# Two transformer blocks: recurrence, latent attention, pooling, cross-attention, routed experts

A Trainium2 kernel in Tile, and a series of changes to it. Each change is traced through the code, then its result is given.

The kernel builds a Python list of steps and parts, and `run` walks it in order, partly inside a manual schedule, with semaphores generated from the recorded reads and writes. Dense products use split operands (`mm3`) accumulated in PSUM tiles of tags `acc` and `pt`, four slots each. `after_x` stores the hidden state permuted in `xs`, so that column `k * 128 + p` carries feature `8p + k`, as a high and a low part. `route` counts tokens per expert and ranks the experts; `gather`, `gu`, `act`, `dn` and `scatter` then run two or four experts per round, adding into the four `acc[t, c]` tiles that `residual` opens. After the region closes, `overflow` handles experts that received more tokens than their slots under a runtime condition.

## The inputs

The reference program's inputs, by name, type and shape:

~~~text
x: float32 [1, 256, 1024]
p: float32 [1, 1, 256, 256]
g_mix: float32 [1, 1024]
w_in: float32 [1, 1024, 5632]
conv_w: float32 [1, 4, 1024]
conv_b: float32 [1, 1024]
w_rg: float32 [1, 16, 64, 64]
b_rg: float32 [1, 1024]
w_ig: float32 [1, 16, 64, 64]
b_ig: float32 [1, 1024]
lru_lambda: float32 [1, 1024]
w_rnn_proj: float32 [1, 1024, 1024]
q_gain: float32 [1, 64]
k_gain: float32 [1, 64]
sinks: float32 [1, 16]
w_attn_proj: float32 [1, 1024, 1024]
w_out: float32 [1, 1024, 1024]
g_mlp: float32 [1, 1024]
w_up: float32 [1, 1024, 4096]
w_down: float32 [1, 4096, 1024]
g_ple: float32 [1, 1024]
w_ple_gate: float32 [1, 1024, 1024]
w_ple_proj: float32 [1, 256, 1024]
mem_2: float32 [1, 256, 1024]
positions_2: int32 [1, 256]
mix_norm_g_2: float32 [1, 1024]
w_in_2: float32 [1, 1024, 3232]
q_norm_g_2: float32 [1, 384]
w_q_up_2: float32 [1, 384, 768]
kv_norm_g_2: float32 [1, 256]
w_kv_up_2: float32 [1, 256, 1024]
w_attn_branch_2: float32 [1, 512, 1024]
pool_w_2: float32 [1, 4, 128, 128]
pool_scale_2: float32 [1, 512]
w_pool_branch_2: float32 [1, 512, 1024]
w_mix_out_2: float32 [1, 1024, 1024]
xattn_norm_g_2: float32 [1, 1024]
mem_norm_g_2: float32 [1, 1024]
w_xq_2: float32 [1, 1024, 1024]
w_xkv_2: float32 [1, 1024, 2048]
w_xo_2: float32 [1, 1024, 1024]
ffn_norm_g_2: float32 [1, 1024]
w_router_group_2: float32 [1, 1024, 4]
b_router_group_2: float32 [1, 4]
w_router_expert_2: float32 [1, 1024, 32]
b_router_expert_2: float32 [1, 32]
w_exp_gate_2: float32 [1, 32, 1024, 256]
w_exp_up_2: float32 [1, 32, 1024, 256]
w_exp_down_2: float32 [1, 32, 256, 1024]
final_norm_g_2: float32 [1024]
~~~

## The kernel

This version passes the check below. Parts that the changes do not touch are left out, as marked.

~~~python
import math
from contextlib import ExitStack
import numpy as np
import concourse.bass as bass
import concourse.tile as tile
from concourse import mybir
from concourse._compat import with_exitstack
from concourse.masks import make_identity
F32 = mybir.dt.float32
F32R = mybir.dt.float32r
BF16 = mybir.dt.bfloat16
I32 = mybir.dt.int32
AF = mybir.ActivationFunctionType
ALU = mybir.AluOpType
AX = mybir.AxisListType
PS = bass.MemoryType.PSUM
S = 256
D = 1024
P = 128
EPS = 1e-6
NEG = -1.0e30
E = 32
FIXED, WIDE = 6, 8
ROUNDS = WIDE // 2 + (E - WIDE) // 4
BATCHES = ROUNDS // 2
_ROWS = [("g_mix", 8), ("conv_w", 32), ("conv_b", 8), ("b_rg", 8), ("b_ig", 8), ("lru_lambda", 8),
         ("g_mlp", 8), ("g_ple", 8),
         ("mix_norm_g_2", 8), ("q_norm_g_2", 3), ("kv_norm_g_2", 2), ("pool_scale_2", 4),
         ("xattn_norm_g_2", 8), ("mem_norm_g_2", 8), ("ffn_norm_g_2", 8), ("ffn_cols", 8)]
_SPLIT_ROW = 88
_FREE = [("q_gain", 64), ("k_gain", 64), ("sinks", 16), ("b_router_group_2", 4), ("b_router_expert_2", 32),
         ("inv_freq", 16)]
_WEIGHTS = ["w_in", "w_rg", "w_ig", "w_rnn_proj", "w_attn_proj", "w_out", "w_up", "w_down", "w_ple_gate",
            "w_ple_proj", "w_in_2", "w_q_up_2", "w_kv_up_2", "w_attn_branch_2", "pool_w_2", "w_pool_branch_2",
            "w_mix_out_2", "w_xq_2", "w_xkv_2", "w_xo_2", "w_exp_gate_2", "w_exp_up_2", "w_exp_down_2"]
def _offsets(items):
    out, o = {}, 0
    for name, n in items:
        out[name] = (o, n)
        o += n
    return out, o
ROW, N_ROW = _offsets(_ROWS)
FREE, N_FREE = _offsets(_FREE)
class Raw:
    def __init__(self, load, kind=None):
        self.load, self.kind, self.uses, self.tile = load, kind, 0, None
        self.ready = lambda: True
class Part:
    def __init__(self, pieces, shape, fn):
        self.pieces, self.shape, self.fn, self.hl = pieces, shape, fn, None
class State:
    def __init__(self, net, kt=8, early=False):
        self.net, self.kt, self.t = net, kt, {}
        self.new = net.early if early else net.act
        self.ss, self.r, self.rh = {}, {}, {}
    def _tile(self, i, j):
        if (i, j) not in self.t:
            self.t[i, j] = self.new([P, min(4, self.kt - 4 * j), S], F32R, name="st")
        return self.t[i, j]
    def v(self, i, kt, t=None, n=None):
        x = self._tile(i, kt // 4)
        c = slice(None) if t is None else slice(t * P, (t + 1) * P)
        return x[:, kt % 4, c] if n is None else x[:, kt % 4:kt % 4 + n, c]
class _Late:
    def __init__(self, get):
        self.get = get
    def v(self, *args):
        return self.get().v(*args)
class Net:
    BIG = (7, 3)
    LEAD = 2
    LANES = 3
    FAST = 18
    def __init__(self, ctx, tc, a, out, dbg=None):
        self.ctx, self.tc, self.nc, self.a, self.out, self.dbg = ctx, tc, tc.nc, a, out, dbg
        pool = lambda **k: ctx.enter_context(tc.tile_pool(**k))
# ... lines 77 to 82 left out
        self.ep = self.early_ctx.enter_context(tc.tile_pool(name="early", bufs=1))
# ... lines 84 to 87 left out
    def act(self, shape, dt=F32, name="a"):
        n = 2 if dt == BF16 else 4
        for d in shape[1:]:
            n *= d
        tag, bufs = ("b", 10) if n <= 1024 else ("c", 8) if n <= 2048 else ("a", 22)
        return self.ap.tile(list(shape), dt, name=name, tag=tag, bufs=bufs)
    def early(self, shape, dt=F32, name="e"):
        return self.ep.tile(list(shape), dt, name=name, tag="e", bufs=6)
    def end_early(self):
        self.early_ctx.close()
        self.wp2 = self.ctx.enter_context(self.tc.tile_pool(name="weights2", bufs=1))
    def small(self, shape, dt=F32, name="s"):
        return self.sp.tile(list(shape), dt, name=name, tag="s", bufs=40)
    def accp(self, shape=(P, 512)):
        return self.pp.tile(list(shape), F32, name="acc", tag="acc", bufs=4)
    def pt(self, shape=(P, 512)):
        return self.pp.tile(list(shape), F32, name="pt", tag="pt", bufs=4)
    def dump(self, name, ap, dt=F32):
        if self.dbg is None or name not in self.dbg:
            return
        nc = self.nc
        t = nc.dram_tensor(f"dbg_{name}", list(ap.shape), dt, kind="ExternalOutput").ap()
        nc.scalar.dma_start(t, ap)
    def step(self, fn):
        self.items.append(fn)
    def part(self, pieces, shape, fn):
        for raw, _, _ in pieces:
            if raw.uses == 0 and not raw.kind:
                self.raws.append(raw)
            raw.uses += 1
        self.items.append(Part(pieces, shape, fn))
    def rawpart(self, raws, fn):
        self.part([(r, None, None) for r in raws], None, fn)
    def later(self, n, fn):
        self.deferred.append([n + 1, fn])
    def flush(self):
        while self.deferred:
            self.deferred.pop(0)[1]()
    def manual(self, engines=None):
        self.region = ExitStack()
        self.region.enter_context(self.tc.manual_schedule(engines=engines))
    def background(self, gen):
        self.queue.append(gen)
        return gen
    def advance(self):
        while len(self.lanes) < self.LANES and self.queue:
            self.lanes.append(self.queue.pop(0))
        for g in list(self.lanes):
            if next(g, self) is self:
                self.lanes.remove(g)
    def join(self):
        self.flush()
        while self.lanes or self.queue:
            self.advance()
    def until(self, gens):
        self.flush()
        while any(g in self.lanes or g in self.queue for g in gens):
            self.advance()
    def big(self, shape, dt, name, second=False):
        if second:
            return self.wp2.tile(list(shape), dt, name=name, tag="big2", bufs=self.BIG[1])
        return self.wp.tile(list(shape), dt, name=name, tag="big", bufs=self.BIG[0])
# ... lines 150 to 170 left out
    def _used(self, raw):
        raw.uses -= 1
        if raw.uses == 0:
            self.live[raw.slot] -= 1 + (raw.slot == "small")
# ... lines 175 to 181 left out
    def run(self):
        self.nload, self.live = 0, {"big": 0, "big2": 0, "small": 0}
        self.reserved = self.LEAD + 2
        self._loads()
        parts = [p for p in self.items if isinstance(p, Part) and p.shape is not None]
        ahead, done = 0, 0
        for it in self.items:
# ... lines 189 to 195 left out
            else:
                while ahead < len(parts) and ahead <= done + min(self.LEAD, done + 1):
                    self._split(parts[ahead])
                    ahead += 1
# ... lines 200 to 215 left out
    def split(self, src, h, l):
        self.nc.scalar.copy(h, src)
        self.nc.vector.tensor_sub(l, src, h.bitcast(F32))
    def trans_gain(self, src, k0, n, gcol=None):
# ... lines 220 to 222 left out
        if gcol is None:
            return p
        x = self.act([P, n, P], name="xg")
        self.nc.vector.tensor_tensor(x, p, gcol[:, k0:k0 + n, None].to_broadcast([P, n, P]), op=ALU.mult)
        return x
    def trans_split(self, srcs, st, k0, n, gcol=None):
        xs = [(t, self.trans_gain(src, k0, n, gcol)) for t, src in srcs]
        for t, x in xs:
            self.split(x, st.v(0, k0, t, n), st.v(1, k0, t, n))
# ... lines 232 to 234 left out
            def first(tile):
                self.nc.sync.dma_start(tile[:, 0:2, 0:n], src[:, 0:2])
                self.load_x(0, 1)
                self.nc.sync.dma_start(tile[:, 2:4, 0:n], src[:, 2:4])
                self.load_x(1, 0, 1)
            return Raw(first)
        return Raw(lambda tile: self.nc.sync.dma_start(tile[:, 0:nk, 0:n], src))
    def mm3(self, acc, xh, xl, wh, wl, start, stop):
        mm = self.nc.tensor.matmul
        mm(acc, xh, wh, start=start, stop=False)
        mm(acc, xl, wh, start=False, stop=False)
        mm(acc, xh, wl, start=False, stop=stop)
# ... lines 247 to 267 left out
            def fn(h, l, b=b):
                acc = (space or self.accp)()[:, 0:S]
                for k in range(KT):
                    self.mm3(acc, h[:, k, :], l[:, k, :], st.v(0, k), st.v(1, k), k == 0, k == KT - 1)
                evac(b, acc)
            self.part([(r, lambda x, k0=k0, b=b: x[:, 0:min(4, KT - k0), b * P:(b + 1) * P],
                        lambda x, k0=k0: x[:, k0:k0 + min(4, KT - k0), :]) for k0, r in rs], [P, KT, P], fn)
    def power(self, ss, n, scale=1.0):
# ... lines 276 to 280 left out
        return r
    def sumsq(self, src, n, junk=None):
        ss = self.small([P, 1])
        if junk is None:
            junk = self.act([P, n], name="junk")
        self.nc.scalar.activation(junk, src, AF.Square, accum_out=ss)
        return ss
    def rstd(self, src, n):
        return self.power(self.sumsq(src, n), n)
    def col(self, name, i=0, n=None):
        o, m = ROW[name]
        n = m if n is None else n
        return self.cols[:, o + i:o + i + n]
    def bc(self, name):
        o, m = FREE[name]
        return self.free[:, o:o + m]
# ... lines 297 to 314 left out
            def ev(t, acc, c=c):
                s = self.X[t][:, c * 512:(c + 1) * 512]
                v.scalar_tensor_tensor(s, acc, factor, s, op0=ALU.mult, op1=ALU.add)
                if t == 1:
                    self.after(c, st_next, gname)
# ... lines 320 to 331 left out
                    def trans():
                        self.trans_split([(u, G[gi, u][:, cs]) for u in range(2)], merged, 4 * c, 4)
# ... lines 334 to 337 left out
            def ev(t, acc, c=c):
                if c == 0:
                    G[gi, t] = self.act([P, D], name="gate")
                self.nc.scalar.activation(G[gi, t][:, c * 512:(c + 1) * 512], acc, AF.Tanh, scale=st.rh[t])
# ... lines 342 to 402 left out
    def setup(self):
# ... lines 404 to 412 left out
        self.ident = cp.tile([P, P], F32, name="ident")
        make_identity(nc, self.ident)
        self.mhalf = cp.tile([P, 16], F32, name="mhalf")
        nc.gpsimd.memset(self.mhalf, -0.5)
        self.cols = cp.tile([P, N_ROW], F32, name="cols")
        def turn(i, r0, n):
            p = self.pt((P, P))
            nc.tensor.transpose(p[:, 0:n], rows[0:n, i, :], self.ident[0:n, 0:n])
            nc.vector.tensor_copy(self.cols[:, r0:r0 + n], p[:, 0:n])
        turn(0, 0, _SPLIT_ROW)
        self.later(1, lambda: turn(1, _SPLIT_ROW, N_ROW - _SPLIT_ROW))
    def load_x(self, c, *ts):
        cs = slice(c * 512, (c + 1) * 512)
        for t in ts:
            self.nc.sync.dma_start(self.X[t][:, cs], self.a["x"][0, t * P:(t + 1) * P, cs])
    def setup1(self):
        nc, a, cp = self.nc, self.a, self.cp
        self.free = cp.tile([P, N_FREE], F32, name="free")
        nc.scalar.dma_start(self.free, a["free"][None, :].broadcast_to([P, N_FREE]))
        self.cs = []
        for t in range(2):
            c = cp.tile([P, 64], F32, name=f"cs{t}")
# ... lines 435 to 437 left out
        for t in range(2):
            r = {}
            for n, g in (("q", self.bc("q_gain")), ("k", self.bc("k_gain"))):
                tb = cp.tile([P, 4, 32], F32, name=f"rope{n}{t}")
# ... lines 442 to 448 left out
        self.identb = cp.tile([P, P], BF16, name="identb")
        nc.gpsimd.tensor_copy(self.identb, self.ident)
        self.mask_band = cp.tile([P, 2, P], BF16, name="mask_band")
        self.mask_chunk = cp.tile([P, 2, P], BF16, name="mask_chunk")
# ... lines 453 to 471 left out
    def later_steps(self):
        yield
        yield from self.setup2()
        yield
        self.setup3()
    def lru_consts(self):
# ... lines 478 to 499 left out
        self.hc = cp.tile([P, 8], F32, name="hc")
        v.tensor_scalar(self.hc, s, -4.0, None, op0=ALU.mult)
        self.hb = {}
        for n in ("b_rg", "b_ig"):
            t = cp.tile([P, 8], F32, name="hb" + n)
# ... lines 505 to 511 left out
        def first():
            self.split(x0, st.v(0, 0, 0, 4), st.v(1, 0, 0, 4))
            self.trans_split([(1, part(0, 1))], st, 0, 4, g)
# ... lines 515 to 527 left out
        def more():
            self.setup1()
            self.lanes.insert(0, self.setup_steps())
# ... lines 531 to 540 left out
    def block1(self):
# ... lines 542 to 546 left out
        KV, Q = {}, {}
# ... lines 548 to 567 left out
        G = {}
# ... lines 569 to 592 left out
    def mark(self, name):
        for t in range(2):
            self.step(lambda t=t: self.dump(f"{name}_{t}", self.X[t]))
# ... lines 596 to 610 left out
            def gate():
                for n, bn, k in (("w_rg", "b_rg", "r"), ("w_ig", "b_ig", "i")):
                    p = self.pt()[:, 0:S]
                    nc.tensor.matmul(p, self.wbd[n][:, j, :], x, start=True, stop=True)
                    nc.scalar.activation(r[k][:, b, :], p, AF.Tanh, scale=0.5, bias=self.hb[bn][:, j:j + 1])
# ... lines 616 to 696 left out
        def heads(gk):
            qs = self.act([P, 4, 2, 64], F32R, name="qs")
            self.split(qr[:, 4 * gk:4 * gk + 4, :], qs[:, :, 0, :], qs[:, :, 1, :])
            return qs
# ... lines 701 to 715 left out
            def ahead(gk=gk):
                if gk < 3:
                    nxt["qs"] = heads(gk + 1)
            yield
            def scores(s, i, gk=gk, qT=qT):
                nc.tensor.matmul(s, self.identb, self.mask_band[:, 1 - t:2, :], start=True, stop=False)
                nc.tensor.matmul(s, qT[:, i, :], self.kT[0][:, gk, 0:nk], start=False, stop=False)
                nc.tensor.matmul(s, qT[:, i, :], self.kT[1][:, gk, 0:nk], start=False, stop=True)
# ... lines 724 to 729 left out
            def out(o, gk=gk):
                self.split(o, st_a.v(0, 2 * gk, t, 2), st_a.v(1, 2 * gk, t, 2))
# ... lines 732 to 734 left out
    def mlp(self, st, st_next):
# ... lines 736 to 749 left out
        def down(hb):
            for c in range(2):
                raw = self.rawload(a["w_down"][0], hb * 4, 4, c * 512, 512)
                for q in range(2):
                    def fn(h, l, c=c, q=q):
                        for t in range(2):
                            if hb == 0 and q == 0:
                                acc[t, c] = self.accp()
                            ts = slice(t * P, (t + 1) * P)
                            for i in range(2):
                                b = 2 * q + i
                                self.mm3(acc[t, c], hid[hb][0][:, b, ts], hid[hb][1][:, b, ts], h[:, i, :], l[:, i, :],
                                         hb == 0 and b == 0, hb == 7 and b == 3)
                        if hb == 7 and q == 1:
                            for t in range(2):
                                s = self.X[t][:, c * 512:(c + 1) * 512]
# ... lines 766 to 781 left out
    def embed(self, c):
        def ev(t, acc):
            self.E_[t, c] = self.act([P, 512], name="e")
            self.nc.scalar.copy(self.E_[t, c], acc)
        self.gemm(_Late(lambda: self.st_p), 2, self.a["w_ple_proj"][0], c * 512, 512, ev)
    def ple(self, st, st_next):
        nc, a = self.nc, self.a
        v = nc.vector
        E_ = self.E_
# ... lines 791 to 801 left out
    def setup2(self):
        nc, cp, v = self.nc, self.cp, self.nc.vector
        self.rope2 = []
        for t in range(2):
# ... lines 806 to 813 left out
            c1 = 6.28125
            c2 = float(np.uint32(np.float32(2.0 * math.pi - c1).view(np.uint32) & np.uint32(0xFFFFF000)).view(np.float32))
            c3 = 2.0 * math.pi - c1 - c2
            for c in (c1, c2, c3):
                v.scalar_tensor_tensor(ang, k, -c, ang, op0=ALU.mult, op1=ALU.add)
            yield
            cs = cp.tile([P, 2, 16], F32, name=f"rope2_{t}")
            lim = float(np.nextafter(np.float32(math.pi), np.float32(0)))
            for i, off in ((0, math.pi / 2), (1, 0.0)):
                x, w = self.small([P, 16]), self.small([P, 16])
# ... lines 824 to 826 left out
                v.tensor_scalar(x, x, lim, -lim, op0=ALU.min, op1=ALU.max)
                nc.scalar.activation(cs[:, i, :], x, AF.Sin)
            self.rope2.append(cs)
    def block2(self, st):
        nc, a = self.nc, self.a
# ... lines 832 to 836 left out
        def ev_q(t, acc):
            lat[t] = self.act([P, 384], name="qlat")
            nc.scalar.mul(lat[t], acc, st.r[t])
        def ev_k(t, acc):
            klat[t] = self.act([P, 288], name="kvlat")
            nc.scalar.mul(klat[t], acc, st.r[t])
            g1.append(self.background(self.mla_lat(t, lat, klat, kr, st_q, st_kv)))
        def ev_u(t, acc):
            U[t] = self.act([P, 512], name="u")
            nc.scalar.mul(U[t], acc, st.r[t])
            if t == 1:
                self.background(self.pool(U, st_po))
# ... lines 849 to 873 left out
        G = {}
# ... lines 875 to 885 left out
        def keys(c):
            def ev(b, acc):
                self.split(acc, st_mk.v(0, 4 * c + b), st_mk.v(1, 4 * c + b))
            self.gemm_fm(self.st_mem, 8, a["w_xkv_2"][0], c * 512, 512, ev)
# ... lines 890 to 892 left out
            def ev(b, acc, c=c):
                self.split(acc, st_xq.v(0, 4 * c + b), st_xq.v(1, 4 * c + b))
# ... lines 895 to 901 left out
            def ev(t, acc, c=c):
                if c == 0:
                    V[t] = self.act([P, D], name="mv")
                nc.scalar.copy(V[t][:, c * 512:(c + 1) * 512], acc)
# ... lines 906 to 916 left out
        def slots(n):
            self.small_slots = n
        def more():
            slots(8)
            self.later(5, lambda: slots(10))
            self.manual()
        self.step(more)
        self.xs, self.lgp = {}, {}
        for c in range(2):
            def ev(t, acc, c=c):
                x = self.X[t][:, c * 512:(c + 1) * 512]
                nc.vector.tensor_tensor(x, acc, x, op=ALU.add)
                if t == 1:
                    self.later(1, lambda: self.after_x(c))
            self.gemm(st_o, 8, a["w_xo_2"][0], c * 512, 512, ev)
        self.mark("h2")
    def after_x(self, c):
        nc, v = self.nc, self.nc.vector
        cs = slice(c * 512, (c + 1) * 512)
        if c == 0:
            self.rf = self.cp.tile([P, 2], F32, name="rf")
            for t in range(2):
                self.xs[t] = [self.act([P, D], F32R, name="xs") for _ in range(2)]
        ps = [self.pt((P, 4, P)) for _ in range(2)]
        for t in range(2):
            for i in range(4):
                nc.tensor.transpose(ps[t][:, i, :], self.X[t][:, c * 512 + i * P:c * 512 + (i + 1) * P], self.ident)
        xT = [self.act([P, 4, P], name="xT") for _ in range(2)]
        sq = lambda t: self.sumsq(self.X[t][:, cs], 512)
        ss = [sq(0)]
        nc.scalar.copy(xT[0], ps[0])
        v.tensor_copy(xT[1], ps[1])
        ss.append(sq(1))
        ms = self.small([P, 2])
        for t in range(2):
            if c == 0:
                self.lgp[t] = self.pt()[:, 0:40]
            for i in range(4):
                k = 4 * c + i
                nc.tensor.matmul(self.lgp[t], xT[t][:, i, :], self.wr[:, k, :], start=k == 0, stop=k == 7)
            v.tensor_scalar(ms[:, t:t + 1], ss[t], 1.0 / D, self.ss[:, t:t + 1] if c else EPS, op0=ALU.mult, op1=ALU.add)
        self.ss = ms
        if c:
            nc.gpsimd.tensor_tensor(self.rf, ms, self.mhalf[:, 0:2], op=ALU.pow)
        for t in range(2):
            nc.scalar.copy(self.eights(self.xs[t][0], c), self.X[t][:, cs].rearrange("q (p k) -> q p k", k=8))
        for t in range(2 - c):
            self.split_rest(c, t)
    def eights(self, x, c):
        return x.rearrange("q (k p) -> q p k", k=8)[:, c * 64:(c + 1) * 64, :]
    def split_rest(self, c, t):
        cs = slice(c * 512, (c + 1) * 512)
        self.nc.vector.tensor_sub(self.eights(self.xs[t][1], c), self.X[t][:, cs].rearrange("q (p k) -> q p k", k=8),
                                  self.eights(self.xs[t][0], c).bitcast(F32))
    def keep(self, acc, n):
        for _ in range(n):
            self.nc.tensor.matmul(acc, self.identr, self.eights(self.xs[0][0], 0), start=True, stop=True)
    def mla_lat(self, t, lat, klat, kr, st_q, st_kv):
        nc, v = self.nc, self.nc.vector
# ... lines 976 to 983 left out
        yield
        self.trans_split([(t, lat[t])], st_q, 0, 3, self.col("q_norm_g_2"))
        self.trans_split([(t, klat[t])], st_kv, 0, 2, self.col("kv_norm_g_2"))
    def mla_k(self, t, kc, kr):
        nc = self.nc
# ... lines 989 to 1012 left out
            def scores(o, i, hg=hg, qT=qT):
                nc.tensor.matmul(o, self.identb, self.mask_chunk[:, 1 - t:2, :], start=True, stop=False)
                nc.tensor.matmul(o, qT[0:96, i, :], self.kT2[hg][0:96, i, 0:nk], start=False, stop=True)
# ... lines 1016 to 1022 left out
            def out(o, hg=hg):
                self.split(o, st_at.v(0, 2 * hg, t, 2), st_at.v(1, 2 * hg, t, 2))
            yield from self.attend(t, scores, 96.0 ** -0.5, None, pv, out)
    def pool(self, U, st_po):
# ... lines 1027 to 1041 left out
        for g in range(4):
            p = self.pt()[:, 0:S]
            nc.tensor.matmul(p, pw[:, g, :], d[:, g, :], start=True, stop=True)
            h, l, s = st_po.v(0, g), st_po.v(1, g), self.col("pool_scale_2", g, 1)
            nc.scalar.mul(h, p, s)
            nc.vector.scalar_tensor_tensor(l, p, s, h.bitcast(F32), op0=ALU.mult, op1=ALU.subtract)
            if g % 2:
                yield
    def memory(self):
        nc = self.nc
        M = []
# ... lines 1053 to 1057 left out
        for t in range(2):
# ... lines 1059 to 1061 left out
            for i in range(2):
                self.trans_split([(t, M[t][:, i * 512:(i + 1) * 512])], self.st_mem, 4 * i, 4,
                                 self.col("mem_norm_g_2"))
                yield
    def xattn(self, t, hp, st_x, st_xq, st_mk, pT):
# ... lines 1067 to 1069 left out
        for i in range(2):
            h = 2 * hp + i
            for k in range(2):
                kt = 2 * h + k
                self.mm3(sc[:, i, :], st_xq.v(0, kt, t), st_xq.v(1, kt, t), st_mk.v(0, kt), st_mk.v(1, kt), k == 0,
                         k == 1)
        yield
# ... lines 1077 to 1097 left out
    def setup3(self):
        nc, cp = self.nc, self.cp
        self.identr = cp.tile([P, P], F32R, name="identr")
        nc.gpsimd.tensor_copy(self.identr, self.ident)
        self.wr = cp.tile([P, 8, 40], F32, name="wr")
        self.br = cp.tile([P, 40], F32, name="br")
        nc.gpsimd.memset(self.wr, 0.0)
        nc.gpsimd.memset(self.br, NEG)
        w = self.act([P, 8, 36], name="wr0")
        nc.scalar.dma_start(w, self.a["w_router"].rearrange("(k p) n -> p k n", p=P))
        g = self.col("ffn_norm_g_2")[:, :, None]
        o, _ = FREE["b_router_group_2"]
        for n, d in ((slice(0, 4), slice(0, 4)), (slice(4, 36), slice(8, 40))):
            nc.gpsimd.tensor_tensor(self.wr[:, :, d], w[:, :, n], g.to_broadcast([P, 8, n.stop - n.start]), op=ALU.mult)
            nc.gpsimd.tensor_copy(self.br[:, d], self.free[:, o + n.start:o + n.stop])
        self.g8 = cp.tile([P, 8], F32, name="g8")
        o, n = ROW["ffn_norm_g_2"]
        rows = self.a["rows"][o:o + n, :].rearrange("r n -> (r n)")
        nc.scalar.dma_start(self.g8, rows.rearrange("(p k) -> p k", k=8))
        self.tri = cp.tile([P, P], BF16, name="tri")
        self.ones = cp.tile([P, P], BF16, name="ones")
        nc.gpsimd.memset(self.ones, 1.0)
        nc.gpsimd.affine_select(self.tri, self.ones, pattern=[[1, P]], base=0, channel_multiplier=-1,
                                compare_op=ALU.is_gt, fill=0.0)
        iota = lambda shape, name, **k: (x := cp.tile(shape, F32, name=name), nc.gpsimd.iota(
            x, channel_multiplier=0, allow_small_or_imprecise_dtypes=True, **k))[0]
        self.slots = iota([P, 64], "slots", pattern=[[1, 64]], base=-1000)
        self.count = cp.tile([P, S], BF16, name="count")
        nc.gpsimd.iota(self.count, pattern=[[1, S]], base=0, channel_multiplier=0, allow_small_or_imprecise_dtypes=True)
        self.firsts = iota([P, BATCHES], "firsts", pattern=[[S, BATCHES]], base=0)
        self.keyof = iota([P, E], "keyof", pattern=[[1, E]], base=0)
        nc.gpsimd.iota(self.keyof[:, 0:FIXED], pattern=[[-19999, FIXED]], base=20000 * FIXED, channel_multiplier=0,
                       allow_small_or_imprecise_dtypes=True)
        self.down8 = cp.tile([P, 8], F32, name="down8")
# ... lines 1132 to 1134 left out
    def route(self):
# ... lines 1136 to 1140 left out
        T = range(2)
# ... lines 1142 to 1157 left out
            v.scalar_tensor_tensor(key[:, t, :], sel[:, t, :], m8[:, t, 0:1], a8[:, t, :], op0=ALU.is_equal, op1=ALU.add)
        for t in T:
            v.max(out=k8[:, t, :], in_=key[:, t, :])
        v.tensor_tensor(oh, key[:, :, None, :].to_broadcast([P, 2, 2, 8]),
                        k8[:, :, 0:2, None].to_broadcast([P, 2, 2, 8]), op=ALU.is_equal)
        s12 = self.small([P, 2, 8])
        v.tensor_tensor(s12, oh[:, :, 0, :], oh[:, :, 1, :], op=ALU.add)
        sel01 = self.act([P, 2, 4, 8], BF16, name="sel01")
        og4 = og[:, :, :, None].to_broadcast([P, 2, 4, 8])
        e4 = lambda x: x[:, :, None, :].to_broadcast([P, 2, 4, 8])
        v.tensor_tensor(sel01, e4(s12), og4, op=ALU.mult)
        s2 = sel01.rearrange("p t g e -> p t (g e)")
        self.keep(self.acc[0, 1], 10)
        p = self.pt((P, 3, E))
        nc.tensor.matmul(p[:, 0, :], self.tri, s2[:, 0, :], start=True, stop=True)
        nc.tensor.matmul(p[:, 1, :], self.ones, s2[:, 0, :], start=True, stop=False)
        nc.tensor.matmul(p[:, 1, :], self.tri, s2[:, 1, :], start=False, stop=True)
        nc.tensor.matmul(p[:, 2, :], self.ones, s2[:, 0, :], start=True, stop=False)
        nc.tensor.matmul(p[:, 2, :], self.ones, s2[:, 1, :], start=False, stop=True)
        self.keep(self.acc[0, 1], 4)
        self.pm = self.cp.tile([P, 2, E], F32, name="pm")
        v.scalar_tensor_tensor(self.pm, s2, -1000.0, p[:, 0:2, :], op0=ALU.mult, op1=ALU.add)
        key, rest = self.cp.tile([P, E], F32, name="key"), [self.act([P, E], name="rest") for _ in range(2)]
        order = self.cp.tile([P, E], F32, name="order")
        self.key, self.order = key, order
        ids = self.cp.tile([P, E], I32, name="ids")
        def places():
            v.scalar_tensor_tensor(key, p[:, 2, :], 64.0, self.keyof, op0=ALU.mult, op1=ALU.add)
            x = key
            for i in range(0, E, 8):
                v.max(out=order[:, i:i + 8], in_=x)
                if i + 8 < E:
# ... lines 1190 to 1195 left out
        def slots():
            sel2 = self.cp.tile([P, 2, 2, E], F32, name="sel2")
# ... lines 1198 to 1214 left out
            first, over = self.small([P, 4]), self.small([P, 4])
            v.tensor_scalar(first, place, 32.0, 32.0 * WIDE, op0=ALU.mult, op1=ALU.add)
            v.scalar_tensor_tensor(first, place, 64.0, first, op0=ALU.mult, op1=ALU.min)
            v.tensor_tensor(first, first, pos, op=ALU.add)
            v.tensor_scalar(over, place, float(WIDE), 32.0, op0=ALU.is_lt, op1=ALU.mult)
            v.scalar_tensor_tensor(over, pos, -32.0, over, op0=ALU.add, op1=ALU.is_ge)
            v.scalar_tensor_tensor(first, over, 8192.0, first, op0=ALU.mult, op1=ALU.add)
            self.slot = self.cp.tile([P, 4, BATCHES], F32, name="slot")
# ... lines 1223 to 1225 left out
        def weights():
# ... lines 1227 to 1229 left out
            w = self.cp.tile([P, 2, 2], F32, name="w12")
# ... lines 1231 to 1242 left out
            self.cws = self.cp.tile([P, 2, 2, E + 1], F32R, name="cws")
# ... lines 1244 to 1252 left out
            most = self.small([P, 3])
            v.tensor_reduce(most[:, 0:1], p[:, 2, 0:FIXED], axis=AX.X, op=ALU.max)
            v.tensor_scalar(most[:, 0:1], most[:, 0:1], 64.0, None, op0=ALU.mult)
            v.tensor_copy(most[:, 1:2], order[:, FIXED:FIXED + 1])
            v.tensor_scalar(most[:, 2:3], order[:, WIDE:WIDE + 1], 64.0 * 32, None, op0=ALU.add)
            top = self.small([P, 1])
            v.tensor_reduce(top, most, axis=AX.X, op=ALU.max)
            self.most = self.cp.tile([P, 1], I32, name="most")
            v.tensor_copy(self.most, top)
        return places, weights
    def moe(self):
# ... lines 1264 to 1266 left out
        class Expert:
            def __init__(self, place):
                self.place, self.value = place, place if place < FIXED else None
            def of(_, w):
                if _.value is None:
# ... lines 1272 to 1276 left out
        def known(raw, e):
            raw.ready = lambda: e.place < FIXED or self.ids is not None
            return raw
        def load_m(e, w):
            def f(parts):
                rows = e.of(w).rearrange("(p k) n -> p (k n)", k=8)
                n = 2048 // len(parts)
                for i, x in enumerate(parts):
                    nc.sync.dma_start(x.rearrange("p a b -> p (a b)"), rows[:, i * n:(i + 1) * n])
            return known(Raw(f, "g"), e)
        def load_d(e):
            def f(parts):
                rows = e.of(wd).rearrange("(p f) n -> p f n", f=2)
                if len(parts) == 1:
                    nc.sync.dma_start(parts[0].rearrange("p (f c) n -> p f (c n)", f=2), rows)
                else:
                    for f in range(2):
                        nc.sync.dma_start(parts[f].rearrange("p c n -> p (c n)"), rows[:, f])
            return known(Raw(f, "d"), e)
        xs = self.xs
        def m_of(raw, k):
            n = 8 // len(raw)
            return raw[k // n].rearrange("p a b -> p (a b)")[:, k % n * 256:(k % n + 1) * 256]
        d_of = lambda raw, f, c: raw[0][:, 2 * f + c, :] if len(raw) == 1 else raw[f][:, c, :]
        oh, xg, stt, cwc, rsl = {}, {}, {}, {}, {}
        NP, NB = ROUNDS, BATCHES
        experts = [Expert(i) for i in range(E)]
        wide = WIDE // 2
        place0 = lambda p: 2 * p if p < wide else WIDE + 4 * (p - wide)
        of_round = lambda p: experts[place0(p):place0(p + 1)]
        own = lambda p: [slice(i, i + (64 if p < wide else 32)) for i in range(0, P, 64 if p < wide else 32)]
# ... lines 1308 to 1318 left out
                                       op1=ALU.add)
        def gather(b, kts):
            for k in kts:
                if k % 4 == 0:
                    xg[b, k // 4] = self.act([P, 4, S], name="xg")
                p = self.pt()[:, 0:S]
                n = 0
                for t in range(2):
                    for i in range(2):
                        nc.tensor.matmul(p, xs[t][i][:, k * P:(k + 1) * P], oh[b, t],
                                         start=n == 0, stop=n == 3)
                        n += 1
                nc.scalar.mul(xg[b, k // 4][:, k % 4, :], p, self.g8[:, k:k + 1])
        def slots_of(b):
            n = E + 1
            p = self.pt((P, 2, 2 * n))
            for j in range(2):
                for t in range(2):
                    nc.tensor.matmul(p[:, j, :], oh[b, t][:, j * P:(j + 1) * P],
                                     self.cws[:, t].rearrange("p a e -> p (a e)"), start=t == 0, stop=t == 1)
            sb = self.act([P, 2, 2 * n], name="csb")
            v.tensor_copy(sb, p)
            c, r = self.small([P, 2]), self.small([P, 2])
            v.tensor_tensor(r, sb[:, :, E], sb[:, :, n + E], op=ALU.add)
            for j in range(2):
                for i, q in enumerate(own(2 * b + j)):
                    e = place0(2 * b + j) + i
                    v.tensor_tensor(c[q, j:j + 1], sb[q, j, e:e + 1], sb[q, j, n + e:n + e + 1], op=ALU.add)
            v.scalar_tensor_tensor(c, c, 4.0, r, op0=ALU.mult, op1=ALU.mult)
            v.tensor_tensor(c, c, r, op=ALU.mult)
            cwc[b], rsl[b] = c, r
            q = self.pt((P, 2, 2, P))
            for j in range(2):
                for t in range(2):
                    nc.tensor.transpose(q[:, j, t, :], oh[b, t][:, j * P:(j + 1) * P].bitcast(F32), self.ident)
            stt[b] = self.act([P, 2, 2, P], F32R, name="sT")
            nc.scalar.copy(stt[b], q)
        def prepare0():
# ... lines 1357 to 1365 left out
            places()
            gather(0, range(8))
            weights()
        self.step(prepare0)
        acc, guP, hid, hT, y = {}, {}, {}, {}, {}
        self.acc = acc
        def gu(p, i, tiles):
            if i == 0:
                guP[p] = self.pt()
            b, j = divmod(p, 2)
            for k in range(8):
                for x, q in zip(tiles, own(p)):
                    nc.tensor.matmul(guP[p][q, i * 256:(i + 1) * 256],
                                     xg[b, k // 4][:, k % 4, j * P + q.start:j * P + q.stop], m_of(x, k), start=k == 0,
                                     stop=k == 7)
        def act(p):
            b, j = divmod(p, 2)
            g, u = guP[p][:, 0:256], guP[p][:, 256:512]
            th, h = self.act([P, 256], name="th"), self.act([P, 256], name="hid")
            nc.scalar.activation(th, g, AF.Tanh, scale=rsl[b][:, j:j + 1])
            v.scalar_tensor_tensor(th, th, 1.0, g, op0=ALU.add, op1=ALU.mult)
            v.scalar_tensor_tensor(h, th, cwc[b][:, j:j + 1], u, op0=ALU.mult, op1=ALU.mult)
            hid[p] = h
# ... lines 1389 to 1403 left out
        def scatter(p, cols=range(2)):
            b, j = divmod(p, 2)
            for c in cols:
                for t in range(2):
                    for i in range(2):
                        nc.tensor.matmul(acc[t, c], stt[b][:, j, t, :], y[p, c][i], start=False,
                                         stop=p == NP - 1 and i == 1)
        def residual(c):
            for t in range(2):
                for i in range(2):
                    nc.tensor.matmul(acc[t, c], self.identr, self.eights(xs[t][i], c), start=i == 0,
                                     stop=False)
        self.ids = None
# ... lines 1417 to 1423 left out
        def first(p, tiles):
            gu(p, 0, tiles)
            b, j = divmod(p, 2)
            if p == 0:
                slots_of(0)
                residual(1)
            if b < NB - 1 and j == 0:
                onehots(b + 1)
        def down(p, tiles):
            trans(p)
            if p:
                scatter(p - 1, [0])
            dn(p, tiles)
            if p:
                scatter(p - 1, [1])
        def second(p, tiles):
            b, j = divmod(p, 2)
            gu(p, 1, tiles)
            act(p)
            if b < NB - 1 and j:
                gather(b + 1, range(8))
                slots_of(b + 1)
        for p in range(NP):
            self.rawpart(gus[p][0], lambda *tiles, p=p: first(p, tiles))
            if p:
                self.rawpart(ds[p - 1], lambda *tiles, p=p: down(p - 1, tiles))
            self.rawpart(gus[p][1], lambda *tiles, p=p: second(p, tiles))
        self.step(lambda: scatter(NP - 2))
        self.step(self.final_gain)
        def last(*tiles):
            trans(NP - 1)
            for c in range(2):
                dn(NP - 1, tiles, [c])
# ... lines 1457 to 1460 left out
    def final_gain(self):
        self.gfin = self.act([P, D], name="gfin")
        self.nc.sync.dma_start(self.gfin, self.a["final_norm_g_2"][None, :].broadcast_to([P, D]))
    def write(self, x):
        nc, v, g = self.nc, self.nc.vector, self.gfin
        ss = [[self.small([P, 1]) for _ in range(2)] for _ in range(2)]
        xg = [self.act([P, 512], name="xgf") for _ in range(2)]
        for c in range(2):
            for t in range(2):
                ss[t][c] = self.sumsq(x[t][c], 512)
                if c == 0:
                    v.tensor_tensor(xg[t], x[t][0], g[:, 0:512], op=ALU.mult)
        r = []
        for t in range(2):
# ... lines 1475 to 1477 left out
        for t in range(2):
            ts = slice(t * P, (t + 1) * P)
            o = self.act([P, 512], name="o")
            v.scalar_tensor_tensor(o, x[t][1], r[t], g[:, 512:D], op0=ALU.mult, op1=ALU.mult)
            nc.sync.dma_start(self.out[0, ts, 512:D], o)
            nc.scalar.mul(xg[t], xg[t], r[t])
            nc.sync.dma_start(self.out[0, ts, 0:512], xg[t])
    def overflow(self):
        nc, v, a = self.nc, self.nc.vector, self.a
        most = nc.values_load(self.most[0:1, 0:1], min_val=0, max_val=64 * (S + E + 1))
        with self.tc.If(most >= 64 * 65):
            left, m = self.act([P, 2 * E]), self.act([P, 2, 2, E])
            cap = self.act([P, E], name="cap")
            v.tensor_scalar(cap, self.key, self.order[:, WIDE - 1:WIDE], 32.0, op0=ALU.is_ge, op1=ALU.mult)
            v.tensor_scalar(cap, cap, 32.0 - 1000.0, None, op0=ALU.add)
            l3 = left.rearrange("p (t e) -> p t e", t=2)
# ... lines 1494 to 1496 left out
                v.tensor_tensor(m[:, :, k, :], m[:, :, k, :], l3, op=ALU.mult)
            v.tensor_tensor(l3, m[:, :, 0, :], m[:, :, 1, :], op=ALU.add)
            xT = [self.act([P, 4, S], name="xT") for _ in range(2)]
            for t in range(2):
                xn = self.act([P, D], name="xn")
                v.tensor_tensor(xn, *(x.bitcast(F32) for x in self.xs[t]), op=ALU.add)
                v.tensor_scalar(xn, xn, self.rf[:, t:t + 1], None, op0=ALU.mult)
                for i in range(2):
                    p = self.pt((P, 4, P))
                    for k in range(4):
                        kt = 4 * i + k
                        nc.tensor.transpose(p[:, k, :], xn[:, kt * P:(kt + 1) * P], self.ident)
                        nc.scalar.mul(xT[i][:, k, t * P:(t + 1) * P], p[:, k, :], self.g8[:, kt:kt + 1])
            self.X = [self.act([P, D], name="x") for _ in range(2)]
            for t in range(2):
                for c in range(2):
                    v.tensor_copy(self.X[t][:, c * 512:(c + 1) * 512], self.acc[t, c])
            for e in range(E):
                w = []
                for n in ("w_exp_gate_2", "w_exp_up_2"):
                    x = self.big([P, 8, 256], F32, "wo")
                    nc.sync.dma_start(x, a[n][0, e].rearrange("(p k) n -> p k n", k=8))
                    w.append(x)
                wd = self.big([P, 2, D], F32, "wo")
                nc.sync.dma_start(wd, a["w_exp_down_2"][0, e].rearrange("(f p) n -> p f n", p=P))
                hid = self.act([P, 2, S], name="ho")
                for f in range(2):
                    q = []
                    for i in range(2):
                        p = self.pt()[:, 0:S]
                        for k in range(8):
                            nc.tensor.matmul(p, w[i][:, k, f * P:(f + 1) * P], xT[k // 4][:, k % 4, :], start=k == 0,
                                             stop=k == 7)
                        q.append(p)
# ... lines 1531 to 1546 left out
    n.manual()
    n.setup()
    st = n.block1()
    n.block2(st)
    n.step(lambda: n.join())
    n.moe()
    n.run()
    n.region.close()
    n.overflow()
def pack(inputs):
    g_ = {k: np.ascontiguousarray(v) for k, v in inputs.items()}
    arr = {n: g_[n] for n in ["x", "p", "mem_2", "positions_2", "final_norm_g_2"] + _WEIGHTS}
    g_["ffn_cols"] = np.ascontiguousarray(g_["ffn_norm_g_2"].reshape(2, P, 4).transpose(0, 2, 1))
    arr["rows"] = np.concatenate([g_[n].reshape(-1, P) for n, _ in _ROWS], axis=0)
    inv = (np.float32(1.0) / np.float32(10000.0) ** (np.arange(0, 32, 2, dtype=np.float32) / np.float32(32)))
    arr["free"] = np.concatenate([inv.astype(np.float32) if n == "inv_freq" else g_[n].reshape(-1) for n, _ in _FREE])
    f = (np.float64(10000.0) ** (-np.arange(0, 64, 2) / 64)).astype(np.float32)
    ang = np.arange(S, dtype=np.float32)[:, None] * f[None, :]
    arr["cs"] = np.concatenate([np.cos(ang), np.sin(ang)], axis=1).astype(np.float32)
    band = np.zeros((S, 4, S))
    for g, w in enumerate((2, 4, 8, 16)):
        for t in range(S):
            n = min(t + 1, w)
            band[t + 1 - n:t + 1, g, t] = 1.0 / n
            band[t, g, t] -= 1.0
    arr["band"] = band.astype(np.float32)
    arr["w_router"] = np.concatenate([g_["w_router_group_2"][0], g_["w_router_expert_2"][0]], axis=1)
    return {k: np.ascontiguousarray(v) for k, v in arr.items()}
def build(arr, dbg=None):
    import concourse.bacc as _bacc
    nc = _bacc.Bacc("TRN2", target_bir_lowering=False, num_devices=1)
    a = {n: nc.dram_tensor(f"in_{n}_dram", v.shape, mybir.dt.from_np(v.dtype), kind="ExternalInput").ap()
         for n, v in arr.items()}
    out = nc.dram_tensor("out_0_dram", (1, S, D), F32, kind="ExternalOutput").ap()
# ... lines 1581 to 1583 left out
def kernel(**inputs):
    from concourse.bass_utils import run_bass_kernel_spmd as _run
    arr = pack(inputs)
    nc = build(arr)
    r = _run(nc, [{f"in_{n}_dram": v for n, v in arr.items()}], core_ids=[0])
    return r.results[0]["out_0_dram"]
~~~

## The check

Each version is built for the chip and then run in the instruction-level simulator with its race detector on. The run must end, and the outputs must be finite and agree with the reference within bounds. A version can fail by a data race (a PSUM bank conflict among them), a semaphore race, a deadlock, NaN or inf, wrong values, a read of memory that it has not written, or a refusal by the build. The simulator fills memory that was never written with NaN and refuses most reads of bytes that still belong to an earlier tile. Tile gives a tile its slot at its first write; tiles of one tag take their slots in the order in which the code first writes them, while other ready work may be reordered; a deadlock over slots is found when the kernel is built.

## Change 1, to the kernel above

~~~diff
--- before.py
+++ after.py
@@ -1167,14 +1167,12 @@
         e4 = lambda x: x[:, :, None, :].to_broadcast([P, 2, 4, 8])
         v.tensor_tensor(sel01, e4(s12), og4, op=ALU.mult)
         s2 = sel01.rearrange("p t g e -> p t (g e)")
-        self.keep(self.acc[0, 1], 10)
         p = self.pt((P, 3, E))
         nc.tensor.matmul(p[:, 0, :], self.tri, s2[:, 0, :], start=True, stop=True)
         nc.tensor.matmul(p[:, 1, :], self.ones, s2[:, 0, :], start=True, stop=False)
         nc.tensor.matmul(p[:, 1, :], self.tri, s2[:, 1, :], start=False, stop=True)
         nc.tensor.matmul(p[:, 2, :], self.ones, s2[:, 0, :], start=True, stop=False)
         nc.tensor.matmul(p[:, 2, :], self.ones, s2[:, 1, :], start=False, stop=True)
-        self.keep(self.acc[0, 1], 4)
         self.pm = self.cp.tile([P, 2, E], F32, name="pm")
         v.scalar_tensor_tensor(self.pm, s2, -1000.0, p[:, 0:2, :], op0=ALU.mult, op1=ALU.add)
         key, rest = self.cp.tile([P, E], F32, name="key"), [self.act([P, E], name="rest") for _ in range(2)]
~~~

The two calls of `keep`, which issued ten and four matmuls into `self.acc[0, 1]` around the counting matmuls of `route`, are removed. Two things are to be checked: whether `residual(1)` opens all of `acc[0, 1]` with `start=True` before any `scatter` adds to it, and whether the `acc` tiles still get their slots without a deadlock when `keep` no longer makes a first write.

`residual(1)` is called in `first` for `p` = 0 and issues two matmuls into each `acc[t, 1]` with `start=i == 0`. The moving operand `self.eights(xs[t][i], c)` has 64 x 8 = 512 columns and `identr` has 128, so the `i` = 0 matmul writes all 512 fp32 columns on all 128 partitions, one whole 2 KiB bank. The Trainium skill's PSUM page says that such a matmul clears the written bits of that bank and overwrites. Nothing that `keep` wrote could survive it, and nothing depends on it. The first `scatter` into column half 1 is `scatter(0, [1])` in `down(1, ...)`, a later item that writes the same tile and is ordered behind it.

Tag `acc` has `bufs=4`, and the `acc[t, c]` keys give four tiles, so each has a slot of its own in any order of first writes. Earlier holders, such as those of the `w_xo_2` product, end with their `ev`, which reads the accumulator into `X` and needs no expert tile. Of the printed lines, `residual(1)` is now the first that writes `acc[0, 1]`, and the tile takes its slot there. The counting matmuls use `p`, a `pt` tile in another bank.

Verdict: it passes the check.

Result: the version passed the check.

## Change 2, on top of change 1

~~~diff
--- before.py
+++ after.py
@@ -1110,10 +1110,6 @@
         for n, d in ((slice(0, 4), slice(0, 4)), (slice(4, 36), slice(8, 40))):
             nc.gpsimd.tensor_tensor(self.wr[:, :, d], w[:, :, n], g.to_broadcast([P, 8, n.stop - n.start]), op=ALU.mult)
             nc.gpsimd.tensor_copy(self.br[:, d], self.free[:, o + n.start:o + n.stop])
-        self.g8 = cp.tile([P, 8], F32, name="g8")
-        o, n = ROW["ffn_norm_g_2"]
-        rows = self.a["rows"][o:o + n, :].rearrange("r n -> (r n)")
-        nc.scalar.dma_start(self.g8, rows.rearrange("(p k) -> p k", k=8))
         self.tri = cp.tile([P, P], BF16, name="tri")
         self.ones = cp.tile([P, P], BF16, name="ones")
         nc.gpsimd.memset(self.ones, 1.0)
@@ -1326,7 +1322,7 @@
                         nc.tensor.matmul(p, xs[t][i][:, k * P:(k + 1) * P], oh[b, t],
                                          start=n == 0, stop=n == 3)
                         n += 1
-                nc.scalar.mul(xg[b, k // 4][:, k % 4, :], p, self.g8[:, k:k + 1])
+                nc.scalar.mul(xg[b, k // 4][:, k % 4, :], p, self.col("ffn_cols", k, 1))
         def slots_of(b):
             n = E + 1
             p = self.pt((P, 2, 2 * n))
@@ -1504,7 +1500,7 @@
                     for k in range(4):
                         kt = 4 * i + k
                         nc.tensor.transpose(p[:, k, :], xn[:, kt * P:(kt + 1) * P], self.ident)
-                        nc.scalar.mul(xT[i][:, k, t * P:(t + 1) * P], p[:, k, :], self.g8[:, kt:kt + 1])
+                        nc.scalar.mul(xT[i][:, k, t * P:(t + 1) * P], p[:, k, :], self.col("ffn_cols", kt, 1))
             self.X = [self.act([P, D], name="x") for _ in range(2)]
             for t in range(2):
                 for c in range(2):
@@ -1554,7 +1550,7 @@
 def pack(inputs):
     g_ = {k: np.ascontiguousarray(v) for k, v in inputs.items()}
     arr = {n: g_[n] for n in ["x", "p", "mem_2", "positions_2", "final_norm_g_2"] + _WEIGHTS}
-    g_["ffn_cols"] = np.ascontiguousarray(g_["ffn_norm_g_2"].reshape(2, P, 4).transpose(0, 2, 1))
+    g_["ffn_cols"] = np.ascontiguousarray(g_["ffn_norm_g_2"].reshape(P, 8).T)
     arr["rows"] = np.concatenate([g_[n].reshape(-1, P) for n, _ in _ROWS], axis=0)
     inv = (np.float32(1.0) / np.float32(10000.0) ** (np.arange(0, 32, 2, dtype=np.float32) / np.float32(32)))
     arr["free"] = np.concatenate([inv.astype(np.float32) if n == "inv_freq" else g_[n].reshape(-1) for n, _ in _FREE])
~~~

The tile `g8` and its load are removed, `gather` and `overflow` take their scale from `ffn_cols`, and `pack` lays `ffn_cols` out as `reshape(P, 8).T`. Two things are to be checked: whether column `k` of `ffn_cols` holds on partition `p` the gain of feature `8p + k`, and whether the second `turn` has filled those columns of `self.cols` before `gather` reads them.

`reshape(P, 8).T` gives 8 rows of 128, row `k` holding gain `8p + k` at position `p`, and `turn` transposes each row into a column of `self.cols`. `eights` maps column `k * 128 + p` of `xs` to `[q, p, k]` and is filled from `X` read as `(p k)` with `k=8`, so that column carries feature `8p + k`. The `gather` matmul over `xs[t][i][:, k * P:(k + 1) * P]` puts that feature on partition `p`, and so does the transpose of `xn` in `overflow`. Both multiply by `self.col("ffn_cols", ..., 1)`, which is gain `8p + k`, the value that `g8` held. No printed line of the version before reads `ffn_cols`, so none of them depended on its old layout.

The entries before `ffn_cols` sum to 129 rows, so it occupies columns 129 to 136. The second `turn` covers 88 to 136, 49 rows. `setup` defers it through `self.later`, and `flush` calls everything deferred. `join` begins with `flush`, and `n.step(lambda: n.join())` is listed before `n.moe()` appends `prepare0`. The write of `self.cols` is therefore issued before `gather(0, range(8))`, whose `nc.scalar.mul` waits for it as a read after write.

Verdict: it passes the check.

Result: the version passed the check.

## Change 3, on top of change 2

~~~diff
--- before.py
+++ after.py
@@ -942,7 +942,7 @@
             for i in range(4):
                 nc.tensor.transpose(ps[t][:, i, :], self.X[t][:, c * 512 + i * P:c * 512 + (i + 1) * P], self.ident)
         xT = [self.act([P, 4, P], name="xT") for _ in range(2)]
-        sq = lambda t: self.sumsq(self.X[t][:, cs], 512)
+        sq = lambda t: self.sumsq(self.X[t][:, cs], 512, self.xs[t][0][:, cs])
         ss = [sq(0)]
         nc.scalar.copy(xT[0], ps[0])
         v.tensor_copy(xT[1], ps[1])
@@ -1163,12 +1163,14 @@
         e4 = lambda x: x[:, :, None, :].to_broadcast([P, 2, 4, 8])
         v.tensor_tensor(sel01, e4(s12), og4, op=ALU.mult)
         s2 = sel01.rearrange("p t g e -> p t (g e)")
+        self.keep(self.acc[0, 1], 10)
         p = self.pt((P, 3, E))
         nc.tensor.matmul(p[:, 0, :], self.tri, s2[:, 0, :], start=True, stop=True)
         nc.tensor.matmul(p[:, 1, :], self.ones, s2[:, 0, :], start=True, stop=False)
         nc.tensor.matmul(p[:, 1, :], self.tri, s2[:, 1, :], start=False, stop=True)
         nc.tensor.matmul(p[:, 2, :], self.ones, s2[:, 0, :], start=True, stop=False)
         nc.tensor.matmul(p[:, 2, :], self.ones, s2[:, 1, :], start=False, stop=True)
+        self.keep(self.acc[0, 1], 4)
         self.pm = self.cp.tile([P, 2, E], F32, name="pm")
         v.scalar_tensor_tensor(self.pm, s2, -1000.0, p[:, 0:2, :], op0=ALU.mult, op1=ALU.add)
         key, rest = self.cp.tile([P, E], F32, name="key"), [self.act([P, E], name="rest") for _ in range(2)]
~~~

In `after_x`, `sumsq` now writes its squares into `self.xs[t][0][:, cs]` rather than a `junk` tile, and the two `keep` calls return to `route`. Two things are to be checked: whether columns of `xs[t][0]` filled through `eights` for one `c` stay intact when `sumsq` runs for the other, and whether `residual(1)` overwrites all that `keep` leaves in `acc[0, 1]`.

`eights` with `c` = 0 selects columns `k * 128 + p` for `p` 0 to 63 and all eight `k`: the lower half of every 128-column block, across all 1024 columns. With `c` = 1 it selects the upper halves. `cs` cuts differently: for `c` = 1 it is columns 512 to 1023, the whole of blocks 4 to 7.

`after_x(0)` fills all lower halves, and `split_rest(0, t)` derives the low parts from them. `after_x(1)` then runs `sq(t)`, which writes squares over columns 512 to 1023, and its copy refills only the upper halves. In each `xs[t][0]`, 4 x 64 = 256 columns keep squares: column 512, which held feature 4, holds the square of `X[t][:, 512]`. The writes are ordered, so this is no race.

`residual(1)` opens `acc[0, 1]` with `start=True` over all 512 columns, so `keep` leaves nothing there. `gather` for `k` 4 to 7, however, feeds squares to the experts, and `residual` with `c` = 0 reads them as the hidden state for output features `8p + k`, `p` below 64, `k` at least 4.

Verdict: it gives wrong values.

Result: the version gave wrong values.

~~~text
output 0 (1, 256, 1024): relative error 1.392e+00 (under 2e-2 is asked for); farthest at (0, 55, 271): 73.28307342529297 for -2.350276470184326
~~~

## Change 4, on top of change 2

~~~diff
--- before.py
+++ after.py
@@ -20,7 +20,7 @@
 EPS = 1e-6
 NEG = -1.0e30
 E = 32
-FIXED, WIDE = 6, 8
+FIXED, WIDE = 4, 8
 ROUNDS = WIDE // 2 + (E - WIDE) // 4
 BATCHES = ROUNDS // 2
 _ROWS = [("g_mix", 8), ("conv_w", 32), ("conv_b", 8), ("b_rg", 8), ("b_ig", 8), ("lru_lambda", 8),
@@ -1163,12 +1163,14 @@
         e4 = lambda x: x[:, :, None, :].to_broadcast([P, 2, 4, 8])
         v.tensor_tensor(sel01, e4(s12), og4, op=ALU.mult)
         s2 = sel01.rearrange("p t g e -> p t (g e)")
+        self.keep(self.acc[0, 1], 10)
         p = self.pt((P, 3, E))
         nc.tensor.matmul(p[:, 0, :], self.tri, s2[:, 0, :], start=True, stop=True)
         nc.tensor.matmul(p[:, 1, :], self.ones, s2[:, 0, :], start=True, stop=False)
         nc.tensor.matmul(p[:, 1, :], self.tri, s2[:, 1, :], start=False, stop=True)
         nc.tensor.matmul(p[:, 2, :], self.ones, s2[:, 0, :], start=True, stop=False)
         nc.tensor.matmul(p[:, 2, :], self.ones, s2[:, 1, :], start=False, stop=True)
+        self.keep(self.acc[0, 1], 4)
         self.pm = self.cp.tile([P, 2, E], F32, name="pm")
         v.scalar_tensor_tensor(self.pm, s2, -1000.0, p[:, 0:2, :], op0=ALU.mult, op1=ALU.add)
         key, rest = self.cp.tile([P, E], F32, name="key"), [self.act([P, E], name="rest") for _ in range(2)]
~~~

`FIXED` drops from 6 to 4, so places 4 and 5 take their experts from the ranking, and the two `keep` calls return to `route`. Two things are to be checked: whether `keyof` still ranks the fixed experts first, in order, with keys that decode to the right `ids`, and whether weight loads for places 4 and 5 wait for `ids` yet get slots without a deadlock.

With `FIXED` = 4 the second `iota` writes 80000, 60001, 40002 and 20003 into `keyof`; the other experts keep their number `e`. `places` adds 64 times the count, at most 64 x 256 = 16384. The largest key of fixed expert `e + 1` stays 20000 - 16385 = 3615 below the smallest of `e`, and the largest ranked key, 16384 + 31 = 16415, is below 20003. `order` thus begins with experts 0 to 3, which `Expert.value` names directly. Places 4 and 5 hold 64 times the count plus `e`, with `e` below 32 in the low six bits, exact in fp32. `most` reads counts `0:4` and `order[:, 4:5]`, so every wide place is covered.

`place0` gives rounds 0 and 1 the places 0 to 3, so places 4 and 5 are first used in round 2. `known` keeps their loads back until `self.ids` is set; an unissued load has written nothing and holds no slot. `prepare0`, which calls `places()`, is a plain step listed before every `rawpart` of the experts and consumes no weight. The loads wait for `places()`, and `places()` waits for none of them. What `keep` writes is overwritten by the `start=True` matmul of `residual(1)`.

Verdict: it passes the check.

Result: the version passed the check.
